# A change to a kernel

A Trainium2 kernel in raw Bass. Each change is traced through the code before it is run; then its result is given, and at the end why.

## The inputs

From the reference program:

~~~python
D_MODEL = 1024
BATCH = 1
SEQ = 512
DEPTH = 1
HEAD_DIM = 64
FOX_HEADS = 6
FOX_WIDTH = FOX_HEADS * HEAD_DIM
POOL_GROUPS = 4
POOL_GROUP_DIM = 64
POOL_WINDOWS = (2, 4, 8, 16)
POOL_WIDTH = POOL_GROUPS * POOL_GROUP_DIM
NSA_HEADS = 6
NSA_KV_HEADS = 2
NSA_REP = NSA_HEADS // NSA_KV_HEADS
NSA_WIDTH = NSA_HEADS * HEAD_DIM
KV_WIDTH = NSA_KV_HEADS * HEAD_DIM
N_BRANCH = 3
CMP_LEN = 32
CMP_STRIDE = 16
CMP_HIDDEN = 256
SEL_BLOCK = 64
SEL_TOPN = 16
WINDOW = 512
FORCE_SCORE = 1.0e4
Q_BLOCK = 128
MIX_WIDTH = FOX_WIDTH + POOL_WIDTH + NSA_WIDTH
IN_SPLITS = (FOX_WIDTH, FOX_WIDTH, FOX_WIDTH, FOX_HEADS, POOL_WIDTH, NSA_WIDTH,
             KV_WIDTH, KV_WIDTH, KV_WIDTH, KV_WIDTH, KV_WIDTH, KV_WIDTH, NSA_HEADS * N_BRANCH)
IN_WIDTH = 3 * FOX_WIDTH + FOX_HEADS + POOL_WIDTH + NSA_WIDTH + 6 * KV_WIDTH + NSA_HEADS * N_BRANCH
MEM_LEN = 256
MEM_HEADS = 4
MEM_HEAD_DIM = D_MODEL // MEM_HEADS
N_GROUPS = 4
EXPERTS_PER_GROUP = 4
FINE_TOP_K = 2
EXPERT_FF = 512
~~~

The reference program's inputs, by name, type and shape:

~~~text
x: float32 [1, 512, 1024]
mem: float32 [1, 256, 1024]
mix_norm_g: float32 [1, 1024]
w_in: float32 [1, 1024, 2584]
fox_forget_b: float32 [1, 6]
pool_w: float32 [1, 4, 64, 64]
pool_scale: float32 [1, 256]
cmp_pe_k: float32 [1, 32, 64]
cmp_pe_v: float32 [1, 32, 64]
cmp_w1_k: float32 [1, 2048, 256]
cmp_w2_k: float32 [1, 256, 64]
cmp_w1_v: float32 [1, 2048, 256]
cmp_w2_v: float32 [1, 256, 64]
nsa_gate_b: float32 [1, 18]
w_out: float32 [1, 1024, 1024]
xattn_norm_g: float32 [1, 1024]
mem_norm_g: float32 [1, 1024]
xattn_wq: float32 [1, 1024, 1024]
xattn_wk: float32 [1, 1024, 1024]
xattn_wv: float32 [1, 1024, 1024]
xattn_wo: float32 [1, 1024, 1024]
ffn_norm_g: float32 [1, 1024]
router_coarse_w: float32 [1, 1024, 4]
router_coarse_b: float32 [1, 4]
router_fine_w: float32 [1, 1024, 16]
router_fine_b: float32 [1, 16]
exp_w_gate: float32 [1, 16, 1024, 512]
exp_w_up: float32 [1, 16, 1024, 512]
exp_w_down: float32 [1, 16, 512, 1024]
final_norm_g: float32 [1024]
~~~

## The kernel

This version passes the check below. Parts that the changes do not touch are left out, as marked.

~~~python
import concourse.bass as bass
from concourse import mybir
from contextlib import ExitStack
F32 = mybir.dt.float32
F32R = mybir.dt.float32r
BF16 = mybir.dt.bfloat16
I32 = mybir.dt.int32
ALU = mybir.AluOpType
ACT = mybir.ActivationFunctionType
AX = mybir.AxisListType
P = 128
D = 1024
KD = D // P
T = 512
NT = T // P
DH = 64
# ... lines 17 to 30 left out
MEM = 256
MT = MEM // P
MEM_H = 4
NEXP = 16
NGRP = 4
PER = 4
FF = 512
KF = FF // P
EPS = 1e-6
ROUT_W = NGRP + NEXP
PIECE = 2048
RAW = 3
SPLIT = 2
# ... lines 44 to 57 left out
def build(nc, A, C, out):
    O = offsets()
    with ExitStack() as ctx:
        def sb(name, shape, dt=F32):
            return ctx.enter_context(nc.sbuf_tensor(name, shape, dt))
        def sem(name):
            return ctx.enter_context(nc.semaphore(name))
        def dram(name, shape, dt=F32):
            return nc.dram_tensor(name, shape, dt, kind="Internal").ap()
        raw = sb("raw", [P, RAW, PIECE])
        whi = sb("whi", [P, SPLIT, PIECE], F32R)
        wlo = sb("wlo", [P, SPLIT, PIECE], F32R)
        ahi = sb("ahi", [P, KD, T], F32R)
# ... lines 71 to 77 stand in the diff
        ident = sb("ident", [P, P])
        bfc = sb("bfc", [P, 5 * P], BF16)
        wsm_hi = sb("wsm_hi", [P, KD, SMALL_W], F32R)
        wsm_lo = sb("wsm_lo", [P, KD, SMALL_W], F32R)
        wrt_hi = sb("wrt_hi", [P, KD, ROUT_W], F32R)
        wrt_lo = sb("wrt_lo", [P, KD, ROUT_W], F32R)
# ... lines 84 to 90 left out
        rbias = sb("rbias", [P, ROUT_W])
# ... lines 92 to 100 left out
        zeroi = sb("zeroi", [P, 1], I32)
        ltok = sb("ltok", [P, NLIST], I32)
        lwt = sb("lwt", [P, NLIST])
        xidx = sb("xidx", [P, 1], I32)
        yidx = sb("yidx", [P, 1], I32)
        yw = sb("yw", [P, 1])
# ... lines 107 to 112 stand in the diff
            n = 1
            for s in shape:
                n *= s
            ap = arena[:, at:at + n]
            if len(shape) == 1:
                return ap, at + n
# ... lines 119 to 136 left out
        X, at = carve(0, NT, D)
# ... lines 138 to 143 left out
        KG = [tok[:, b, :].rearrange("p (g t) -> p g t", g=NSA_G) for b in range(2)]
# ... lines 145 to 151 left out
        rT = work[0:ROUT_W, 2080:2080 + T]
# ... lines 153 to 173 left out
        def cols(w, c0, n):
            return w[:, c0:c0 + n].rearrange("(k p) n -> p k n", p=P)
        win, wout = A["w_in"][0], A["w_out"][0]
        wq, wk, wv, wo = (A[f"xattn_w{c}"][0] for c in "qkvo")
        pieces = []
        groups = []
        KEY = {}
        def piece(key, loads, grps):
            KEY[key] = len(pieces)
            for kind, idx, c0, n, eng in grps:
                groups.append((len(pieces), kind, idx, c0, n, eng))
            pieces.append(loads)
# ... lines 186 to 190 left out
        pair("fq1", win, O["fq"] + 256, O["kcm"])
        two("fk0", win, O["fk"])
        pair("fk1", win, O["fk"] + 256, O["vcm"])
        two("pool", win, O["pool"], "dve")
        two("nq0", win, O["nq"])
        for kv, w in enumerate((A["cmp_w1_k"][0], A["cmp_w1_v"][0])):
            wv_ = w.rearrange("(j p) n -> p j n", p=P)
            for b in range(2):
                piece(f"c{kv}{b}", [(0, wv_[:, 8 * b:8 * b + 8, :])], [("C", 2 * kv + b, 0, 0, None)])
        pair("nq1", win, O["nq"] + 256, O["ksl"])
        piece("fv0", [(0, cols(win, O["fv"], 256))], [("T", t, 0, 256, "act") for t in range(NT)])
        piece("fv1", [(0, cols(win, O["fv"] + 256, P)), (P, cols(win, O["vsl"], P))],
              [("T", t, 0, 256, "act") for t in range(NT)])
        piece("win", [(0, cols(win, O["kwn"], P)), (P, cols(win, O["vwn"], P))],
              [("F", 0, 0, P, "act")] + [("T", t, P, P, "act") for t in range(NT)])
        for b in range(4):
            piece(f"out{b}", [(0, cols(wout, 256 * b, 256))], [("T", t, 0, 256, "dve") for t in range(NT)])
        for b in range(4):
            piece(f"mk{b}", [(0, cols(wk, 256 * b, 256))], [("F", f, f * P, P, "act") for f in range(2)])
        for b in range(4):
            piece(f"mv{b}", [(0, cols(wv, 256 * b, 256))], [("T", t, 0, 256, "act") for t in range(MT)])
# ... lines 212 to 218 stand in the diff
        of_piece = [[g for g, x in enumerate(groups) if x[0] == n] for n in range(ND)]
        raw_need = []
        for n in range(ND):
            before = raw_need[n - RAW] if n >= RAW else 0
            raw_need.append(before + 16 * len(pieces[n]))
        def moe_raw(m):
            i = m % MRAW
            return raw[:, (ND + i) % RAW, :] if i < RAW else raw_x[:, i - RAW, :]
        def moe_full(m):
            i = m % MRAW
            if i < RAW:
                return raw_full[(ND + i) % RAW], raw_need[ND - RAW + i] + 16 * (m // MRAW + 1)
            return rawx_full[i - RAW], 16 * (m // MRAW + 1)
        def moe_split(m):
            i = m % MSPLIT
            if i < SPLIT:
# ... lines 235 to 241 stand in the diff
        for i in range(NT):
            UN += [(i, "c", g, 0) for g in range(NSA_G)] + [(i, "f", h, i + 1) for h in range(FOX_H)]
            UN += [(i, b, h, i + 1) for h in range(NSA_H) for b in "sw"]
        UX = [(i, "x", h, MT) for i in range(NT) for h in range(MEM_H)]
        LAG_T, LAG_V = 3, 5
        class Phase:
            def __init__(self, name, units, col0):
# ... lines 249 to 253 left out
                for x in units:
                    self.sidx.append(n)
# ... lines 256 to 262 left out
                self.pv_done = sem(name + "_pv_done")
# ... lines 264 to 266 left out
                self.ot_lo = sem(name + "_ot_lo")
# ... lines 268 to 279 left out
        PA = Phase("A", UN, 0)
        PX = Phase("X", UX, 72)
        raw_full = [sem(f"raw_full{i}") for i in range(RAW)]
        rawx_full = [sem(f"rawx_full{i}") for i in range(MRAW - RAW)]
        hi_done = sem("hi_done")
        lo_done = sem("lo_done")
        grp_done = sem("grp_done")
        evac = {"act": sem("evac_act"), "dve": sem("evac_dve")}
# ... lines 288 to 302 left out
        ntp_lo = sem("ntp_lo")
# ... lines 304 to 341 left out
        route_mm = sem("route_mm")
        rT_done = sem("rT_done")
        logits_done = sem("logits_done")
# ... lines 345 to 355 left out
        xo_out = sem("xo_out")
# ... lines 357 to 371 left out
        NX, NM, N2, N3, N4 = 0, NT, NT + MT, 2 * NT + MT, 3 * NT + MT
        block = ctx.enter_context(nc.Block())
        def wait_consumed(eng, n):
            eng.wait_ge(grp_done, of_piece[n][-1] + 1)
        @block.sync
        def _(sp):
            def load_piece(n):
                if n >= RAW:
                    sp.wait_ge(lo_done, n - RAW + 1)
                for c0, src in pieces[n]:
                    w = src.shape[2]
                    dst = raw[:, n % RAW, :].rearrange("p (k n) -> p k n", k=KD)[:, :, c0:c0 + w]
                    sp.dma_start(dst, src).then_inc(raw_full[n % RAW], 16)
            x_t = A["x"][0].rearrange("(t p) d -> t p d", p=P)
            m_t = A["mem"][0].rearrange("(t p) d -> t p d", p=P)
            for t in range(NT):
                sp.dma_start(X[:, t, :], x_t[t]).then_inc(x_first[t], 16)
            load_piece(0)
            sp.dma_start(wsm[:, :, 0:FOX_H], cols(win, O["ff"], FOX_H)).then_inc(small_in, 16)
            sp.dma_start(wsm[:, :, FOX_H:SMALL_W], cols(win, O["gate"], 3 * NSA_H)).then_inc(small_in, 16)
            sp.dma_start(wrt[:, :, 0:NGRP], cols(A["router_coarse_w"][0], 0, NGRP)).then_inc(small_in, 16)
            sp.dma_start(wrt[:, :, NGRP:ROUT_W], cols(A["router_fine_w"][0], 0, NEXP)).then_inc(small_in, 16)
# ... lines 394 to 403 left out
            sp.wait_ge(PA.scores_done, PA.sidx[last_fox] + 1)
            for t in range(NT):
                sp.dma_start(X[:, t, :], x_t[t]).then_inc(x_in[t], 16)
            load_piece(KEY["out2"])
            sp.wait_ge(PA.pv_done, len(UN))
# ... lines 409 to 413 left out
            def load_expert(w, e, half_, m):
                src = w[bass.ds(e, 1), :, :].rearrange("e (k p) f -> p (e k) f", p=P)
                if w is wd:
                    src = src[:, :, 512 * half_:512 * half_ + 512]
                else:
                    src = src[:, KF * half_:KF * half_ + KF, :]
                dst = moe_raw(m).rearrange("p (k f) -> p k f", k=KF)
                sp.dma_start(dst, src).then_inc(moe_full(m)[0], 16)
            for m, (w, e) in enumerate(((wg, 0), (wg, 0), (wu, 0), (wu, 0), (wg, 1), (wg, 1))):
                if m < RAW:
                    sp.wait_ge(lo_done, ND + m - RAW + 1)
                else:
                    sp.wait_ge(grp_done, of_piece[KEY["xo0"]][0] + 1)
                load_expert(w, e, m % 2, m)
            for t in range(NT):
                sp.wait_ge(evac["dve"], evacs(of_piece[ND - 1][t], "dve"))
                sp.dma_start(xod[t * P:(t + 1) * P, :], X[:, t, :]).then_inc(xo_out, 16)
                sp.wait_ge(h_done, N3 + t + 1)
                sp.dma_start(h3d[t * P:(t + 1) * P, :], tok[:, 2 + (N3 + t) % 2, :]).then_inc(h3_out[t], 16)
            sp.wait_ge(route_done, 1)
            turns = sp.value_load(etab[0:1, MAXCH:MAXCH + 1], min_val=NEXP - 2, max_val=MAXCH - 3)
            def load_turn(j, loads):
                for i, (w, e) in enumerate(loads):
                    sp.wait_ge(lo_done, 6 * (j - 1) + (ND + i + 1))
# ... lines 438 to 448 left out
            for t in range(NT):
                sp.dma_start(X[:, t, :], xo_t[t]).then_inc(last_in[t], 16)
            for t in range(NT):
                sp.wait_ge(h_done, N4 + t + 1)
# ... lines 453 to 456 left out
        def _(pool):
# ... lines 458 to 478 left out
            for g in range(4):
                lo = DH * (g % 2)
                pool.dma_start(wpool[lo:lo + DH, g // 2, lo:lo + DH], A["pool_w"][0, g]).then_inc(const2_in, 16)
# ... lines 482 to 485 left out
            pool.memset(arena[64:P, 0:qk_end], 0.0).then_inc(rows_zero, 1)
# ... lines 487 to 501 left out
            pool.wait_ge(xo_out, 16 * NT)
            def copy_tokens(dst, c):
                pool.tensor_tensor(dst[0:CHUNK, :], ltok[0:CHUNK, bass.ds(c, 1)], zeroi[0:CHUNK, :], ALU.add).then_inc(steps, 1)
# ... lines 505 to 507 left out
            def pause():
                pool.tensor_tensor(spare[:, 1:2], spare[:, 0:1], spare[:, 0:1], ALU.add).then_inc(steps, 1)
# ... lines 510 to 512 left out
            def add():
                pool.indirect_dma_start(xod, bass.IndirectOffsetOnAxis(ap=yidx[0:CHUNK, :], axis=0),
                                        tok[0:CHUNK, 2, :], None, compute_op=ALU.add).then_inc(y_out, 16)
# ... lines 516 to 541 left out
            add()
# ... lines 543 to 545 left out
            pool.tensor_tensor(spare[:, 1:2], spare[:, 0:1], spare[:, 0:1], ALU.add).then_inc(adds_done, 1)
            for q in range(N4, N4 + NT):
                rms(q)
        @block.scalar
        def _(act):
            a = nc.scalar
            chain = [0]
            def link(ins):
                chain[0] += 1
                ins.then_inc(ach, 1)
                act.wait_ge(ach, chain[0])
            act.dma_start(ident[:, :], C["ident"]).then_inc(ident_in, 16)
            g_mix, g_x, g_m, g_f, g_o = (A[n] for n in ("mix_norm_g", "xattn_norm_g", "mem_norm_g", "ffn_norm_g",
                                                        "final_norm_g"))
# ... lines 560 to 575 stand in the diff
                a.activation(moe_split(m)[0], moe_raw(m), ACT.Copy).then_inc(hi_done, 1)
            def square(q, src, dst=None):
                if q >= 2 and q < N4:
                    act.wait_ge(ntp_done, 2 * (q - 1))
                a.activation(tok[:, 2 + q % 2, :] if dst is None else dst, src, ACT.Square, accum_out=stat[:, 0, q:q + 1]).then_inc(ss_done, 1)
            def norm_hi(q, dst, t):
                for b in range(2):
                    act.wait_ge(ntp_done, 2 * q + b + 1)
                    src = ps[4 + 2 * (q % 2) + b][:, :].rearrange("p (k t) -> p k t", k=4)
                    a.activation(dst[:, 4 * b:4 * b + 4, t * P:(t + 1) * P], src, ACT.Copy).then_inc(ntp_hi, 1)
            def heads_out(dst, h0, bank, scale, last_inc=True):
                a.activation(dst[0:64, h0, :], bank[0:64, :], ACT.Copy, scale=scale)
                return a.activation(dst[0:64, h0 + 1, :], bank[64:128, :], ACT.Copy, scale=scale)
            def compress_in(kv, bank):
                for g in range(NSA_G):
                    a.activation(KG[kv][0:64, g, :], bank[64 * g:64 * g + 64, :], ACT.Copy)
                    ins = a.activation(KG[kv][64:128, g, 0:T - 1], bank[64 * g:64 * g + 64, 1:T], ACT.Copy)
                return ins
            def evacuate(n):
                key = ORDER[n]
                for g in of_piece[n]:
                    _, kind, idx, c0, w, eng = groups[g]
                    if eng != "act":
                        continue
                    act.wait_ge(grp_done, g + 1)
                    b = ps[g % DRING]
                    if key == "fq0":
                        ins = heads_out(Qf, 2 * idx, b, DH ** -0.5)
                    elif key == "fk0":
                        ins = heads_out(Kf, 2 * idx, b, 1.0)
                    elif key in ("fq1", "fk1"):
                        kv = key == "fk1"
                        if idx == 0:
                            ins = heads_out(Kf if kv else Qf, 4, b, 1.0 if kv else DH ** -0.5)
                        else:
                            ins = compress_in(int(kv), b)
                    elif key == "nq0":
                        ins = heads_out(Qn, 2 * idx, b, DH ** -0.5)
                    elif key == "nq1":
                        ins = heads_out(Qn, 4, b, DH ** -0.5) if idx == 0 else heads_out(Ks, 0, b, 1.0)
                    elif key == "fv0":
                        ins = a.activation(Vf[:, idx, 0:256], b[:, 0:256], ACT.Copy)
                    elif key == "fv1":
                        a.activation(Vf[:, idx, 256:384], b[:, 0:P], ACT.Copy)
                        ins = a.activation(Vs[:, idx, :], b[:, P:2 * P], ACT.Copy)
                    elif key == "win":
                        ins = heads_out(Kw, 0, b, 1.0) if kind == "F" else \
                            a.activation(Vw[:, idx, :], b[:, 0:P], ACT.Copy)
                    elif key[:2] == "mk":
                        ins = a.activation(KTm[:, 2 * int(key[2]) + idx, :], b[:, 0:MEM], ACT.Copy)
                    elif key[:2] == "mv":
                        c = 256 * int(key[2])
                        ins = a.activation(Vm[:, idx, c:c + 256], b[:, 0:256], ACT.Copy)
                    else:
                        assert key[:2] == "xq"
                        ins = a.activation(QTx[:, 2 * int(key[2]) + idx, :], b[:, :], ACT.Copy,
                                           scale=(D // MEM_H) ** -0.5)
                    ins.then_inc(evac["act"], 1)
            def split_after(n):
                if n + SPLIT < ND:
                    split(n + SPLIT)
                else:
                    split_expert(n + SPLIT - ND)
            def dense(n):
                evacuate(n)
                if n not in LATE_SPLITS:
                    split_after(n)
# ... lines 643 to 652 left out
            a.activation(wsm_hi[:, :, :], wsm[:, :, :], ACT.Copy).then_inc(sm_hi, 1)
            a.activation(wrt_hi[:, :, :], wrt[:, :, :], ACT.Copy).then_inc(sm_hi, 1)
# ... lines 655 to 661 left out
            a.activation(fhi[0].rearrange("p j m -> p (j m)"), Fb.rearrange("p a b c -> p (a b c)"),
                         ACT.Copy).then_inc(fhi_done, 1)
            dense(2)
            act.wait_ge(cum_mm, 1)
            a.activation(cumr[:, 0, :], ps[5][0:FOX_H, :], ACT.Copy).then_inc(cum_done, 1)
            a.activation(cumr[:, 1, :], ps[5][0:FOX_H, :], ACT.Copy, scale=-1.0).then_inc(cum_done, 1)
            dense(3)
            act.wait_ge(f_done, 2)
            a.activation(fhi[1].rearrange("p j m -> p (j m)"), Fb.rearrange("p a b c -> p (a b c)"),
                         ACT.Copy).then_inc(fhi_done, 1)
            for n in range(4, KEY["out0"]):
                dense(n)
                key = ORDER[n]
                if key in ("c01", "c11"):
                    kv = int(key[1])
                    act.wait_ge(grp_done, of_piece[n][-1] + 1)
# ... lines 678 to 684 left out
                if key == "fv0":
                    act.wait_ge(kv2_mm, 2)
                    act.wait_ge(pad_done, 1)
                    a.activation(Kc[0:64, :, 0:N_CMP], ps[4][0:64, 0:2 * N_CMP].rearrange("p (g c) -> p g c", g=NSA_G),
                                 ACT.Copy).then_inc(kc_done, 1)
# ... lines 690 to 695 left out
            for f in range(2):
                act.wait_ge(mix_mm, f + 1)
                a.activation(ahi[:, 3 + f, :], ps[6 + f][:, :], ACT.Copy, scale=pscale[:, f, :]).then_inc(mix_hi, 1)
            split_after(KEY["win"])
            def attention(ph):
                for k in range(ph.steps):
# ... lines 702 to 711 left out
                    if ph.has(u):
                        i, kind, h, nb = ph.units[u]
                        act.wait_ge(ph.tp_done, u + 1)
                        if u >= len(PTr):
                            act.wait_ge(ph.pv_done, u - len(PTr) + 1)
# ... lines 717 to 719 left out
                    for r, i, fb in ph.rounds(k):
                        act.wait_ge(ph.ot_done, r + 1)
                        src = ph.ot_bank(r)[:, 0:P * len(fb)].rearrange("p (k t) -> p k t", k=len(fb))
# ... lines 723 to 726 left out
            act.dma_start(gbc[:, :], g_m.to_broadcast([P, D])).then_inc(gain_full, 16)
            dense(KEY["out0"])
            for t in range(MT):
                q = NM + t
                act.wait_ge(mem_in[t], 16)
                act.wait_ge(PA.ot_done, 2 * NT)
                square(q, tok[:, t, :])
            dense(KEY["out1"])
            for t in range(MT):
                norm_hi(NM + t, memhi, t)
            act.wait_ge(h_done, NM + MT)
            act.dma_start(gbc[:, :], g_x.to_broadcast([P, D])).then_inc(gain_full, 16)
            dense(KEY["out2"])
            dense(KEY["out3"])
            for t in range(NT):
                act.wait_ge(evac["dve"], evacs(of_piece[KEY["out3"]][t], "dve"))
                square(N2 + t, X[:, t, :])
                dense(KEY["mk0"] + t)
                if t:
                    norm_hi(N2 + t - 1, ahi, t - 1)
            norm_hi(N2 + NT - 1, ahi, NT - 1)
            act.wait_ge(h_done, N3)
# ... lines 749 to 757 stand in the diff
            for t in range(NT):
                act.wait_ge(evac["dve"], evacs(of_piece[ND - 1][t], "dve"))
# ... lines 760 to 767 stand in the diff
            act.dma_start(gbc[:, :], g_o.rearrange("(a n) -> a n", a=1).to_broadcast([P, D])).then_inc(gain_full, 16)
            R = work[:, 0:2048]
            act.wait_ge(r_step, 1)
            a.activation(R[:, 96:112], R[:, 80:96], ACT.Exp).then_inc(r_exp, 1)
            act.wait_ge(r_step, 2)
            a.activation(R[:, 392:396], R[:, 388:392], ACT.Exp).then_inc(r_exp, 1)
            def xg_hi_out(n):
                for b in range(2):
                    act.wait_ge(xg_tp, n + b + 1)
                    a.activation(xghi[:, 4 * b:4 * b + 4, :], ps[2 + b][:, 0:4 * CHUNK].rearrange("p (k t) -> p k t", k=4),
                                 ACT.Copy).then_inc(xg_hi, 1)
# ... lines 779 to 782 left out
            def he_hi_out(n):
                act.wait_ge(he_tp, n)
                a.activation(hehi, ps[6][:, 0:KF * CHUNK].rearrange("p (k t) -> p k t", k=KF), ACT.Copy).then_inc(he_hi, 1)
# ... lines 786 to 821 left out
            for t in range(NT):
                q = N4 + t
                act.wait_ge(last_in[t], 16)
                square(q, X[:, t, :], tok[:, t, :])
        @block.vector
        def _(dve):
# ... lines 828 to 832 left out
                return chain[0]
            def link(ins):
                dve.wait_ge(dch, mark(ins))
            link(v.memset(wpool[:, :, :], 0.0))
            link(v.memset(Vc[0:NSA_R * CMP_PAD, :, :], 0.0))
# ... lines 838 to 845 stand in the diff
                hi, lo = moe_split(m)
                v.tensor_tensor(lo, moe_raw(m), hi.bitcast(F32), ALU.subtract).then_inc(lo_done, 1)
            def norm(q, src, dst=None):
                dve.wait_ge(ss_done, q + 1)
                v.tensor_scalar(stat[:, 1, q:q + 1], stat[:, 0, q:q + 1], 1.0 / D, EPS, ALU.mult, ALU.add)\
                    .then_inc(ms_done, 1)
                dve.wait_ge(rms_done, q + 1)
                v.scalar_tensor_tensor(tok[:, 2 + q % 2, :] if dst is None else dst, src, stat[:, 2, q:q + 1], gbc[:, :],
                                       ALU.mult, ALU.mult).then_inc(h_done, 1)
            def norm_lo(q, dst, hi, t):
                for b in range(2):
                    dve.wait_ge(ntp_hi, 2 * q + b + 1)
                    src = ps[4 + 2 * (q % 2) + b][:, :].rearrange("p (k t) -> p k t", k=4)
                    sl = (slice(None), slice(4 * b, 4 * b + 4), slice(t * P, (t + 1) * P))
                    v.tensor_tensor(dst[sl], src, hi[sl].bitcast(F32), ALU.subtract).then_inc(ntp_lo, 1)
            def pool_tile(f, bank):
                v.tensor_copy(Ub[:, 16:UW], bank[:, :]).then_inc(evac["dve"], 1)
                dve.wait_ge(evac["dve"], f + 1)
                lo_w = POOL_WINDOWS[2 * f]
                src, dst = Ub, Sa
                width = 1
                spans = {}
                while width < POOL_WINDOWS[2 * f + 1]:
# ... lines 869 to 873 left out
                    src, dst = dst, (Sb if dst is Sa else Sa)
# ... lines 875 to 885 left out
            def compress_blocks(kv):
                g_kcm = of_piece[KEY["fq1" if kv == 0 else "fk1"]][1]
                dve.wait_ge(evac["act"], evacs(g_kcm, "act"))
# ... lines 889 to 891 left out
                for g in range(NSA_G):
                    src = KG[kv][:, g, :]
# ... lines 894 to 901 left out
                v.tensor_tensor(flo[kv].rearrange("p j m -> p (j m)"), Fb.rearrange("p a b c -> p (a b c)"),
                                fhi[kv].rearrange("p j m -> p (j m)").bitcast(F32), ALU.subtract).then_inc(flo_done, 1)
            def evacuate(n, only=range(NT)):
                key = ORDER[n]
                for g in of_piece[n]:
                    _, kind, idx, c0, w, eng = groups[g]
                    if idx not in only:
                        continue
                    if eng != "dve":
                        continue
                    dve.wait_ge(grp_done, g + 1)
                    b = ps[g % DRING]
                    if key == "pool":
                        pool_tile(idx, b)
                    else:
                        c = 256 * int(key[-1])
                        if key == "out0":
                            dve.wait_ge(x_in[idx], 16)
                        v.tensor_tensor(X[:, idx, c:c + 256], b[:, 0:256], X[:, idx, c:c + 256], ALU.add)\
                            .then_inc(evac["dve"], 1)
            def split_after(n):
                if n + SPLIT < ND:
                    split(n + SPLIT)
                else:
                    split_expert(n + SPLIT - ND)
            def dense(n):
                evacuate(n)
                if n not in LATE_SPLITS:
                    split_after(n)
# ... lines 931 to 941 left out
            v.tensor_tensor(wsm_lo[:, :, :], wsm[:, :, :], wsm_hi[:, :, :].bitcast(F32), ALU.subtract).then_inc(sm_lo, 1)
            v.tensor_tensor(wrt_lo[:, :, :], wrt[:, :, :], wrt_hi[:, :, :].bitcast(F32), ALU.subtract).then_inc(sm_lo, 1)
# ... lines 944 to 1004 left out
            for f in range(2):
                dve.wait_ge(mix_hi, f + 1)
                v.scalar_tensor_tensor(alo[:, 3 + f, :], ps[6 + f][:, :], pscale[:, f, :],
                                       ahi[:, 3 + f, :].bitcast(F32), ALU.mult, ALU.subtract).then_inc(mix_lo, 1)
            split_after(KEY["win"])
            def attention(ph):
                marks = {}
                for k in range(ph.steps):
# ... lines 1013 to 1026 left out
                    if ph.has(u):
                        i, kind, h, nb = ph.units[u]
                        c = ph.col0 + ph.sidx[u]
                        dve.wait_ge(ph.pv_done, u + 1)
# ... lines 1031 to 1043 left out
                        else:
# ... lines 1045 to 1047 left out
                            v.scalar_tensor_tensor(ot[:, c0:c0 + DH], b[:, 0:DH], coef[:, c:c + 1], ot[:, c0:c0 + DH],
                                                   ALU.mult, ALU.add).then_inc(ph.o_done, 1)
# ... lines 1050 to 1056 left out
                    for r, i, fb in ph.rounds(k):
                        dve.wait_ge(ph.ot_hi, r + 1)
                        src = ph.ot_bank(r)[:, 0:P * len(fb)].rearrange("p (k t) -> p k t", k=len(fb))
                        sl = (slice(None), slice(fb[0], fb[0] + len(fb)), slice(i * P, (i + 1) * P))
                        v.tensor_tensor(alo[sl], src, ahi[sl].bitcast(F32), ALU.subtract).then_inc(ph.ot_lo, 1)
            attention(PA)
            dense(KEY["out0"])
            dve.wait_ge(gain_full, 32)
            for t in range(MT):
                norm(NM + t, tok[:, t, :])
            dense(KEY["out1"])
            for t in range(MT):
                norm_lo(NM + t, memlo, memhi, t)
            dense(KEY["out2"])
            dense(KEY["out3"])
            dve.wait_ge(gain_full, 48)
            for t in range(NT):
                norm(N2 + t, X[:, t, :])
                dense(KEY["mk0"] + t)
                if t:
                    norm_lo(N2 + t - 1, alo, ahi, t - 1)
# ... lines 1078 to 1112 stand in the diff
                link(v.tensor_tensor(e, e, tiew[:, :].unsqueeze(1).to_broadcast(bc4), ALU.mult))
                link(v.tensor_reduce(R[:, at + 16:at + 20], e, AX.X, ALU.max))
                link(v.tensor_tensor(o, e, m.to_broadcast(bc4), ALU.is_equal))
                return o
            og = first_max(Lc, 120, cm)
            fm = R[:, 160:224].rearrange("p (t g e) -> p t g e", t=NT, g=NGRP)
# ... lines 1119 to 1121 left out
            link(v.tensor_reduce(f4, fm.rearrange("p t g e -> p t e g"), AX.X, ALU.add))
            m1 = r3(240, 1)
            link(v.tensor_reduce(R[:, 240:244], f4, AX.X, ALU.max))
            o1 = first_max(f4, 244, m1)
            f4b = r3(288, 4)
            link(v.scalar_tensor_tensor(f4b, o1, -1e30, f4, ALU.mult, ALU.add))
            m2 = r3(304, 1)
            link(v.tensor_reduce(R[:, 304:308], f4b, AX.X, ALU.max))
            o2 = first_max(f4b, 308, m2)
            v.tensor_tensor(R[:, 388:392], R[:, 304:308], R[:, 240:244], ALU.subtract).then_inc(r_step, 1)
# ... lines 1132 to 1136 left out
            v.tensor_tensor(ohb, R[:, 400:464], R[:, 464:528], ALU.add).then_inc(onehot_done, 1)
# ... lines 1138 to 1209 left out
            v.scalar_tensor_tensor(ltok[0:CHUNK, :], none, dummy[0:CHUNK, :], found[:, 0:NLIST], ALU.mult, ALU.add).then_inc(list_done, 1)
# ... lines 1211 to 1213 left out
            def xg_lo_out(n):
                for b in range(2):
                    dve.wait_ge(xg_hi, n + b + 1)
                    v.tensor_tensor(xglo[:, 4 * b:4 * b + 4, :], ps[2 + b][:, 0:4 * CHUNK].rearrange("p (k t) -> p k t", k=4),
                                    xghi[:, 4 * b:4 * b + 4, :].bitcast(F32), ALU.subtract).then_inc(xg_lo, 1)
# ... lines 1219 to 1224 left out
            def he_lo_out(n):
                dve.wait_ge(he_hi, n)
                v.tensor_tensor(helo, ps[6][:, 0:KF * CHUNK].rearrange("p (k t) -> p k t", k=KF), hehi.bitcast(F32),
                                ALU.subtract).then_inc(he_lo, 1)
# ... lines 1229 to 1252 left out
            for t in range(NT):
                norm(N4 + t, X[:, t, :], tok[:, t, :])
        @block.tensor
        def _(pe):
            mm = nc.tensor.matmul
            def three(out_, ahi_, alo_, bhi_, blo_, first, last):
                mm(out_, ahi_, bhi_, start=first, stop=False)
                mm(out_, ahi_, blo_, start=False, stop=False)
# ... lines 1261 to 1268 stand in the diff
                    _, kind, idx, c0, w, eng = groups[g]
                    if kind == "C":
                        kv, b = idx // 2, idx % 2
                        pe.wait_ge(flo_done, kv + 1)
                        for j in range(8):
                            ins = three(ps[6 + kv][0:2 * N_CMP, 0:CMP_HID], fhi[kv][:, 8 * b + j, :],
                                        flo[kv][:, 8 * b + j, :], hi[:, j, :], lo[:, j, :],
                                        b == 0 and j == 0, b == 1 and j == 7)
                        ins.then_inc(grp_done, 1)
                        continue
                    if g >= DRING and groups[g - DRING][5]:
# ... lines 1280 to 1287 stand in the diff
                            ins = three(bank[:, 0:nt], hi[:, k, wc], lo[:, k, wc], xh[:, k, :], xl[:, k, :],
                                        k == 0, k == KD - 1)
                        else:
                            tc = slice(idx * P, (idx + 1) * P)
                            ins = three(bank[:, 0:w], xh[:, k, tc], xl[:, k, tc], hi[:, k, c0:c0 + w],
                                        lo[:, k, c0:c0 + w], k == 0, k == KD - 1)
                    ins.then_inc(grp_done, 1)
            def norm_transposes(q):
                pe.wait_ge(h_done, q + 1)
                if q >= 2:
                    pe.wait_ge(ntp_lo, 2 * (q - 1))
                for b in range(2):
                    for m in range(4):
                        c = (4 * b + m) * P
                        ins = nc.tensor.transpose(ps[4 + 2 * (q % 2) + b][:, m * P:(m + 1) * P],
                                                  tok[:, 2 + q % 2, c:c + P], ident[:, :])
                    ins.then_inc(ntp_done, 1)
            pe.wait_ge(ident_in, 16)
            for t in range(NT):
                norm_transposes(NX + t)
            pe.wait_ge(ntp_lo, 2 * NT)
            dense(0)
            def narrow(bank, w_hi, w_lo, n):
                for k in range(KD):
# ... lines 1312 to 1319 stand in the diff
            narrow(ps[5], wsm_hi, wsm_lo, SMALL_W).then_inc(smallT_mm, 1)
            dense(1)
            pe.wait_ge(zT_done, 1)
            to_tokens(ps[4], zT, SMALL_W).then_inc(small_mm, 1)
            dense(2)
            pe.wait_ge(lf_done, 1)
# ... lines 1326 to 1330 left out
            for n in range(3, KEY["out0"]):
                dense(n)
                if ORDER[n] == "nq1":
# ... lines 1334 to 1371 left out
            def attention(ph):
                for k in range(ph.steps):
                    if ph.score(k):
                        i, kind, h, nb = ph.units[k]
                        s = ph.sidx[k]
                        bank = ps[s % 3]
# ... lines 1378 to 1391 left out
                    if ph.has(u):
                        i, kind, h, nb = ph.units[u]
                        bank = ps[3 + u % 2]
# ... lines 1395 to 1408 left out
                    if ph.has(u):
                        i, kind, h, nb = ph.units[u]
                        bank = ps[5 + u % 2]
# ... lines 1412 to 1430 left out
                        ins.then_inc(ph.pv_done, 1)
                    for r, i, fb in ph.rounds(k):
                        pe.wait_ge(ph.o_done, ph.per * (i + 1))
                        if 0 < r < 2 * NT - 1:
                            pe.wait_ge(ph.ot_lo, r)
# ... lines 1436 to 1439 left out
            pe.wait_ge(evac["act"], evacs(of_piece[KEY["out0"]][0] - 1, "act"))
            pe.wait_ge(evac["dve"], evacs(of_piece[KEY["out0"]][0] - 1, "dve"))
            pe.wait_ge(pc_done, 1)
            pe.wait_ge(cumrow_in, 32)
            attention(PA)
            dense(KEY["out0"])
            dense(KEY["out1"])
            for t in range(MT):
                norm_transposes(NM + t)
            dense(KEY["out2"])
            dense(KEY["out3"])
            pe.wait_ge(ntp_lo, 2 * (NM + MT))
            for t in range(NT):
                dense(KEY["mk0"] + t)
                norm_transposes(N2 + t)
            for n in range(KEY["mv0"], KEY["xo0"]):
                if ORDER[n] == "xq0":
                    pe.wait_ge(ntp_lo, 2 * N3)
# ... lines 1458 to 1473 stand in the diff
                for s in range(t + 1):
                    ins = mm(ps[1][:, NEXP * t:NEXP * (t + 1)], ones if s < t else sut, ohb[:, s, :],
                             start=(s == 0), stop=(s == t))
            ins.then_inc(rank_mm, 1)
            for s in range(NT):
# ... lines 1479 to 1487 left out
            def in_piece(bank, m, half_):
                hi, lo = (x.rearrange("p (k f) -> p k f", k=KF) for x in moe_split(m))
                for k in range(KF):
                    kk = KF * half_ + k
                    ins = three(bank[0:CHUNK, :], xghi[:, kk, :], xglo[:, kk, :], hi[:, k, :], lo[:, k, :],
                                kk == 0, kk == KD - 1)
                ins.then_inc(used, 1)
            def down_piece(bank, m):
                hi, lo = (x.rearrange("p (k f) -> p k f", k=KF) for x in moe_split(m))
# ... lines 1497 to 1515 left out
            for m in range(4):
                pe.wait_ge(lo_done, ND + m + 1)
# ... lines 1518 to 1523 left out
            with pe.Fori(1, turns + 2) as j:
# ... lines 1525 to 1527 left out
                for m in range(2):
                    pe.wait_ge(lo_done, n0 + m)
                    in_piece(ps[0], 4 + m, m)
                pe.wait_ge(he_done, j + 1)
                for m in range(2):
                    pe.wait_ge(lo_done, n0 + 2 + m)
# ... lines 1534 to 1537 left out
                for m in range(2):
                    pe.wait_ge(lo_done, n0 + 4 + m)
# ... lines 1540 to 1543 left out
            for m in range(2):
                pe.wait_ge(lo_done, 6 * turns + (NMP + 7 + m))
# ... lines 1546 to 1576 left out
def kernel(**inputs):
# ... lines 1578 to 1586 left out
    A = {n: give(f"in_{n}", _np.asarray(inputs[n])) for n in _INS}
# ... lines 1588 to 1596 left out
~~~

## The check

Each version is built for the chip and then run in the instruction-level simulator with its race detector on. The run must end, and the outputs must be finite and agree with the reference within bounds. A version can fail by a data race, a semaphore race, a deadlock, NaN or inf, wrong values, a read of memory that it has not written, or a refusal by the build. The simulator fills memory that was never written with NaN and refuses most reads of bytes that still belong to an earlier tile. The race detector takes semaphore waits and drains, with what follows from them, as order. Queue order serves between TensorE's matmuls and transposes, except in the row-tile case below; on another engine it does not order a compute instruction's write after an earlier compute instruction's read, whatever the distance. It also counts as data races, when nothing orders them, two engines on one PSUM bank and 32-partition quadrant, reads included; two matmuls from different row tiles of one tiling mode into one bank and quadrant; and two Pool instructions in which different Q7 cores both read or both write the same 16 partitions, the cores being counted from each operand's start partition. A wait on an engine's compute instruction covers its earlier compute instructions. Most reads of SBUF or PSUM bytes last written under another tensor's name are refused, padding included.

## Change 1, to the kernel above

~~~diff
--- before.py
+++ after.py
@@ -71,7 +71,6 @@
         alo = sb("alo", [P, KD, T], F32R)
         mhi = sb("mhi", [P, KD * MEM], F32R)
         mlo = sb("mlo", [P, KD * MEM], F32R)
-        arena = sb("arena", [P, 15040])
         gbc = sb("gbc", [P, D])
         tok = sb("tok", [P, 4, D])
         work = sb("work", [P, 2624])
@@ -107,6 +106,11 @@
         etab = sb("etab", [P, MAXCH + 1], I32)
         tabs = sb("tabs", [P, MAXCH + 4 + NEXP + NT + NLIST + 2 + CHUNK])
         ps = [ctx.enter_context(nc.psum_tensor(f"ps{i}", [P, 512], F32)) for i in range(8)]
+        with nc.sbuf_tensor("arena", [P, 15040], F32) as arena:
+            pass
+        keep = sb("keep", [P, NT * D + KD * (T + MEM)])
+        xo3_hi = sb("xo3_hi", [P, PIECE], F32R)
+        xo3_lo = sb("xo3_lo", [P, PIECE], F32R)
         h3d = dram("h3d", [T + P, D])
         xod = dram("xod", [T + P, D])
         def carve(at, *shape):
@@ -212,7 +216,11 @@
         for b in range(4):
             two(f"xq{b}", wq, 256 * b)
         for b in range(4):
-            piece(f"xo{b}", [(0, cols(wo, 256 * b, 256))], [("T", t, 0, 256, "dve") for t in range(NT)])
+            piece(f"xo{b}", [(0, cols(wo, 256 * b, 256))], [])
+        XO0 = len(groups)
+        for t in range(NT):
+            for b in range(4):
+                groups.append((KEY[f"xo{b}"], "T", t, 0, 256, "dve"))
         ND = len(pieces)
         NMP = ND + 4
         ORDER = sorted(KEY, key=KEY.get)
@@ -235,7 +243,13 @@
                 return whi[:, (ND + i) % SPLIT, :], wlo[:, (ND + i) % SPLIT, :]
             flat = "p k t -> p (k t)"
             return ahi[:, 0:PIECE // T, :].rearrange(flat), alo[:, 0:PIECE // T, :].rearrange(flat)
-        LATE_SPLITS = (KEY["win"], ND - 2, ND - 1)
+        LATE_SPLITS = (KEY["win"],)
+        def split_of(n):
+            if n == KEY["xo2"]:
+                return mhi[:, :], mlo[:, :]
+            if n == KEY["xo3"]:
+                return xo3_hi[:, :], xo3_lo[:, :]
+            return whi[:, n % SPLIT, :], wlo[:, n % SPLIT, :]
         def evacs(g, eng):
             return sum(x[5] == eng for x in groups[:g + 1])
         UN = []
@@ -560,16 +574,20 @@
             act.dma_start(gbc[:, :], g_mix.to_broadcast([P, D])).then_inc(gain_full, 16)
             def split(n):
                 act.wait_ge(raw_full[n % RAW], raw_need[n])
-                if n >= SPLIT:
+                if n == KEY["xo3"]:
+                    act.wait_ge(PX.pv_done, len(UX))
+                elif n == KEY["xo2"]:
+                    wait_consumed(act, KEY["mv3"])
+                elif n >= SPLIT:
                     wait_consumed(act, n - SPLIT)
-                a.activation(whi[:, n % SPLIT, :], raw[:, n % RAW, :], ACT.Copy).then_inc(hi_done, 1)
+                a.activation(split_of(n)[0], raw[:, n % RAW, :], ACT.Copy).then_inc(hi_done, 1)
             def split_expert(m, j=None):
                 full, need = moe_full(m)
                 act.wait_ge(full, need if j is None else 16 * (j - 1) + need)
                 if m < SPLIT:
                     wait_consumed(act, ND + m - SPLIT)
                 elif m < MSPLIT:
-                    act.wait_ge(route_mm, 1)
+                    act.wait_ge(route_mm, NT)
                 else:
                     free = m - MSPLIT + 1
                     act.wait_ge(used, free if j is None else 6 * (j - 1) + free)
@@ -749,9 +767,9 @@
             act.dma_start(gbc[:, :], g_f.to_broadcast([P, D])).then_inc(gain_full, 16)
             for n in range(KEY["mv0"], KEY["xo0"]):
                 dense(n)
+            split(KEY["xo2"])
             attention(PX)
-            for n in range(KEY["xo0"], ND):
-                dense(n)
+            split(KEY["xo3"])
             act.wait_ge(zero_done, 1)
             act.dma_start(h3d[T:T + P, :], tok[:, 0, :]).then_inc(zero_out, 16)
             act.dma_start(xod[T:T + P, :], tok[:, 0, :]).then_inc(zero_out, 16)
@@ -760,8 +778,8 @@
                 if t >= 2:
                     act.wait_ge(h3_out[t - 2], 16)
                 square(N3 + t, X[:, t, :])
-                if t:
-                    norm_hi(N3 + t - 1, ahi, t - 1)
+                if t + 1 < NT:
+                    norm_hi(N3 + t, ahi, t)
             norm_hi(N3 + NT - 1, ahi, NT - 1)
             split_after(ND - 2)
             split_after(ND - 1)
@@ -838,8 +856,8 @@
             v.memset(Kc[:, :, :], 0.0).then_inc(pad_done, 1)
             def split(n):
                 dve.wait_ge(hi_done, n + 1)
-                v.tensor_tensor(wlo[:, n % SPLIT, :], raw[:, n % RAW, :], whi[:, n % SPLIT, :].bitcast(F32),
-                                ALU.subtract).then_inc(lo_done, 1)
+                hi, lo = split_of(n)
+                v.tensor_tensor(lo, raw[:, n % RAW, :], hi.bitcast(F32), ALU.subtract).then_inc(lo_done, 1)
             def split_expert(m, j=None):
                 n = ND + m + 1
                 dve.wait_ge(hi_done, n if j is None else 6 * (j - 1) + n)
@@ -1078,35 +1096,44 @@
             norm_lo(N2 + NT - 1, alo, ahi, NT - 1)
             for n in range(KEY["mv0"], KEY["xo0"]):
                 dense(n)
+            split(KEY["xo2"])
             attention(PX)
+            split(KEY["xo3"])
             v.memset(tok[:, 0, :], 0.0).then_inc(zero_done, 1)
-            for n in range(KEY["xo0"], ND - 1):
-                dense(n)
+            def xo_out(t, half_):
+                for b in (2 * half_, 2 * half_ + 1):
+                    g = XO0 + 4 * t + b
+                    dve.wait_ge(grp_done, g + 1)
+                    v.tensor_tensor(X[:, t, 256 * b:256 * b + 256], ps[g % 2][:, 0:256], X[:, t, 256 * b:256 * b + 256],
+                                    ALU.add).then_inc(evac["dve"], 1)
+            def logits_out(t):
+                dve.wait_ge(route_mm, t + 1)
+                v.tensor_copy(rT[:, t * P:(t + 1) * P], ps[3][0:ROUT_W, 0:P]).then_inc(rT_done, 1)
             dve.wait_ge(gain_full, 64)
-            evacuate(ND - 1, (0, 1))
-            for t in range(NT):
-                norm(N3 + t, X[:, t, :])
-                if t + 2 < NT:
-                    evacuate(ND - 1, (t + 2,))
+            for t in range(NT):
+                xo_out(t, 0)
                 if t:
                     norm_lo(N3 + t - 1, alo, ahi, t - 1)
+                xo_out(t, 1)
+                norm(N3 + t, X[:, t, :])
+                if t:
+                    logits_out(t - 1)
             norm_lo(N3 + NT - 1, alo, ahi, NT - 1)
+            logits_out(NT - 1)
             R = work[:, 0:2048]
             def r3(at, c, t=NT):
                 return R[:, at:at + t * c].rearrange("p (t c) -> p t c", t=t)
-            split_after(ND - 2)
-            split_after(ND - 1)
             L = r3(0, ROUT_W)
-            dve.wait_ge(route_mm, 1)
-            v.tensor_copy(rT, ps[3][0:ROUT_W, :]).then_inc(rT_done, 1)
-            dve.wait_ge(logits_done, 1)
-            link(v.tensor_tensor(L, ps[0][:, 0:NT * ROUT_W].rearrange("p (t c) -> p t c", t=NT),
+            dve.wait_ge(logits_done, NT)
+            link(v.tensor_tensor(L, ps[2][:, 0:NT * ROUT_W].rearrange("p (t c) -> p t c", t=NT),
                                  rbias[:, :].unsqueeze(1).to_broadcast([P, NT, ROUT_W]), ALU.add))
             Lc, Lf = L[:, :, 0:NGRP], L[:, :, NGRP:]
             sh, ex, cm = r3(80, 4), r3(96, 4), r3(112, 1)
             link(v.tensor_reduce(R[:, 112:116], Lc, AX.X, ALU.max))
             bc4 = [P, NT, 4]
             v.tensor_tensor(sh, Lc, cm.to_broadcast(bc4), ALU.subtract).then_inc(r_step, 1)
+            split_after(ND - 2)
+            split_after(ND - 1)
             def first_max(src, at, top):
                 e, m, o = r3(at, 4), r3(at + 16, 1), r3(at + 20, 4)
                 link(v.tensor_tensor(e, src, top.to_broadcast(bc4), ALU.is_equal))
@@ -1261,8 +1288,7 @@
                 return mm(out_, alo_, bhi_, start=False, stop=last)
             def dense(n):
                 pe.wait_ge(lo_done, n + 1)
-                hi = whi[:, n % SPLIT, :].rearrange("p (k n) -> p k n", k=KD)
-                lo = wlo[:, n % SPLIT, :].rearrange("p (k n) -> p k n", k=KD)
+                hi, lo = (x.rearrange("p (k n) -> p k n", k=KD) for x in split_of(n))
                 mem = ORDER[n][:2] in ("mk", "mv")
                 xh, xl, nt = (memhi, memlo, MEM) if mem else (ahi, alo, T)
                 for g in of_piece[n]:
@@ -1280,8 +1306,8 @@
                         e = groups[g - DRING][5]
                         pe.wait_ge(evac[e], evacs(g - DRING, e))
                     bank = ps[g % DRING]
-                    if ORDER[n] in ("out0", "xo0"):
-                        pe.wait_ge((PA if ORDER[n] == "out0" else PX).ot_lo, 2 * (idx + 1))
+                    if ORDER[n] == "out0":
+                        pe.wait_ge(PA.ot_lo, 2 * (idx + 1))
                     for k in range(KD):
                         if kind == "F":
                             wc = slice(c0, c0 + P)
@@ -1312,8 +1338,8 @@
                     ins = three(bank[0:n, 0:T], w_hi[:, k, :], w_lo[:, k, :], ahi[:, k, :], alo[:, k, :],
                                 k == 0, k == KD - 1)
                 return ins
-            def to_tokens(bank, src, n):
-                for t in range(NT):
+            def to_tokens(bank, src, n, tiles=range(NT)):
+                for t in tiles:
                     ins = nc.tensor.transpose(bank[:, t * n:(t + 1) * n], src[:, t * P:(t + 1) * P], ident[0:n, 0:n])
                 return ins
             pe.wait_ge(sm_lo, 1)
@@ -1458,16 +1484,44 @@
                 dense(n)
             pe.wait_ge(evac["act"], evacs(of_piece[KEY["xo0"]][0] - 1, "act"))
             attention(PX)
-            for n in range(KEY["xo0"], ND):
-                dense(n)
-            for t in range(NT):
-                norm_transposes(N3 + t)
-            pe.wait_ge(ntp_lo, 2 * N4)
+            def xo_tile(t):
+                pe.wait_ge(PX.ot_lo, 2 * (t + 1))
+                tc = slice(t * P, (t + 1) * P)
+                for b in range(4):
+                    g = XO0 + 4 * t + b
+                    if t and b == 2:
+                        norm_transposes(N3 + t - 1)
+                    pe.wait_ge(lo_done, KEY[f"xo{b}"] + 1)
+                    if g >= XO0 + 2:
+                        pe.wait_ge(evac["dve"], evacs(g - 2, "dve"))
+                    hi, lo = (x.rearrange("p (k n) -> p k n", k=KD) for x in split_of(KEY[f"xo{b}"]))
+                    for k in range(KD):
+                        ins = three(ps[g % 2][:, 0:256], ahi[:, k, tc], alo[:, k, tc], hi[:, k, :], lo[:, k, :],
+                                    k == 0, k == KD - 1)
+                    ins.then_inc(grp_done, 1)
+            def route_tile(t):
+                pe.wait_ge(ntp_lo, 2 * (N3 + t + 1))
+                if t:
+                    pe.wait_ge(rT_done, t)
+                tc = slice(t * P, (t + 1) * P)
+                for k in range(KD):
+                    ins = three(ps[3][0:ROUT_W, 0:P], wrt_hi[:, k, :], wrt_lo[:, k, :], ahi[:, k, tc], alo[:, k, tc],
+                                k == 0, k == KD - 1)
+                ins.then_inc(route_mm, 1)
+            def logits_tile(t):
+                pe.wait_ge(rT_done, t + 1)
+                to_tokens(ps[2], rT, ROUT_W, (t,)).then_inc(logits_done, 1)
             pe.wait_ge(sm_lo, 2)
-            pe.wait_ge(evac["dve"], evacs(len(groups) - 1, "dve"))
-            narrow(ps[3], wrt_hi, wrt_lo, ROUT_W).then_inc(route_mm, 1)
-            pe.wait_ge(rT_done, 1)
-            to_tokens(ps[0], rT, ROUT_W).then_inc(logits_done, 1)
+            for t in range(NT):
+                xo_tile(t)
+                if t:
+                    route_tile(t - 1)
+                if t > 1:
+                    logits_tile(t - 2)
+            logits_tile(NT - 2)
+            norm_transposes(N3 + NT - 1)
+            route_tile(NT - 1)
+            logits_tile(NT - 1)
             pe.wait_ge(onehot_done, 1)
             ohb = work[:, 2048:2080].bitcast(BF16).rearrange("p (t e) -> p t e", t=NT)
             for t in range(NT):
~~~

### Trace

1. Hunks, in order.
- H1: `arena = sb("arena", [P, 15040])` leaves the ExitStack.
- H2: `arena` is allocated after `ps` in a `with` block that closes at once. `keep`, `xo3_hi` and `xo3_lo` are allocated next.
- H3: the `xo` pieces get no groups. Sixteen groups are appended tile-major from `XO0`.
- H4: `LATE_SPLITS` shrinks. `split_of` maps xo2 to `mhi/mlo` and xo3 to `xo3_hi/lo`.
- H5: ACT `split` gets new waits (`PX.pv_done`, mv3 consumed). `route_mm` need becomes NT.
- H6: ACT splits xo2 before `attention(PX)` and xo3 after it.
- H7: ACT `norm_hi(N3 + t)` moves into the same trip.
- H8: DVE `split` uses `split_of`.
- H9: DVE gains `xo_out` (ps[0], ps[1]) and `logits_out` (ps[3]). Logits come from ps[2], and `split_after` moves later.
- H10 to H12: PE uses `split_of`, drops the xo0 wait, and `to_tokens` takes `tiles`.
- H13: PE gains `xo_tile`, `route_tile` and `logits_tile`.

2. Layout after H2. The `with ...: pass` frees the 15040 words of `arena`, while `carve` still slices `arena[:, at:at + n]`. `keep` has 4·1024 + 8·(512+256) = 4096 + 6144 = 10240 words. If allocation reuses the freed start, `xo3_hi` covers arena words 10240..12288 and `xo3_lo` 12288..14336. The sum 14336 is below 15040, so SBUF use does not grow. `keep` is sized for X (4096), QTx (4096) and KTm (2048). Whether the builder accepts a freed handle and places `keep` there is not shown.

3. Aliasing of xo3 with arena. Question: is the overlapped part of the arena still live? The carves in lines 138 to 151 are left out, so the holder of words 10240..14336 is not printed. Vm (2·1024 words) is the plausible tenant, read by the PV matmuls of phase X. ACT's write waits `act.wait_ge(PX.pv_done, len(UX))`, which covers all PE work through the last PV. DVE's write to `xo3_lo` waits `hi_done` ≥ n+1, which follows from it. Each tensor is written in full under its own name before a read: DVE reads `xo3_hi` after `hi_done`, and PE reads both after `lo_done` ≥ KEY["xo3"]+1. Later arena-name users of those words, if any, are defined in left-out lines.

4. `of_piece` with the new group order. For xo_b it is [XO0+b, XO0+4+b, XO0+8+b, XO0+12+b]. `of_piece[ND - 1][t]` = XO0+4t+3, the last group of tile t. So `evacs(of_piece[ND - 1][t], "dve")` on ACT and SP covers all four column blocks of X[:, t]. SP's `of_piece[KEY["xo0"]][0] + 1` = XO0+1 is unchanged. `split_expert(0)` waits on xo2's last group XO0+14, and `split_expert(1)` on XO0+15. Slot ND%2 held xo0, whose last group is XO0+12, and the other slot held xo1, whose last group is XO0+13. Both are covered.

5. Count order of `hi_done` and `lo_done`. ACT's `dense(xq2)` splits xo0 and `dense(xq3)` splits xo1. Then come `split(xo2)` and `split(xo3)`, so increments stay in piece order. DVE follows the same sequence. The raw slot for xo2 needs `lo_done` ≥ xq3+1, and the slot for xo3 needs xo0's lo. Both come before phase X. The SP lines issuing these loads (409 to 413) are left out.

6. xo2 in `mhi/mlo`. The size is KD·MEM = 2048 = PIECE. By name, `memhi/memlo` view these tensors and are read by the mk and mv matmuls. The write waits `wait_consumed(act, KEY["mv3"])`, and mv3 is the last `mem` piece. DVE's `norm_lo(NM+t)` read of `memhi` precedes those matmuls through `ntp_lo` ≥ 2·(NM+MT). Both earlier readers are thus ordered. Whether phase X reuses `mhi` as scratch lies in left-out lines.

7. Deadlock run, with N3 = 10.
- PE `xo_tile(0)` runs groups 0..3. Groups 2 and 3 wait for evacuations 0 and 1 by DVE `xo_out(0,0)`.
- DVE runs `xo_out(0,1)` and then `norm(10)`, which needs ACT `square(10)`. That waits for evac of group 3, already given, and `ntp_done` ≥ 18, from earlier.
- ACT then blocks in `norm_hi(10)` on `ntp_done` 21 and 22.
- PE `xo_tile(1)` runs groups 4 and 5, then `norm_transposes(10)` (`h_done` ≥ 11). ACT proceeds.
- DVE runs `xo_out(1,0)` and `norm_lo(10)`, so `ntp_lo` = 22. Then `xo_out(1,1)` and `norm(11)`.
- PE `route_tile(0)` needs `ntp_lo` ≥ 22, which is met. DVE's `logits_out(0)` comes after `norm(11)`, which does not depend on the route.
- At t = 2, `square(12)` waits `h3_out[0]`, which SP gives after `h_done` ≥ 11.
- At t = 3, PE transposes q = 12 inside `xo_tile(3)`, then runs `route_tile(2)` (`rT_done` ≥ 2) and `logits_tile(1)`.
- `logits_tile(2)` needs `rT_done` ≥ 3. DVE gives it after `norm(13)`, whose square needs `ntp_done` ≥ 24, long met. Then come transposes 13, `norm_lo(13)`, route 3 and logits 3.
No cycle appears.

8. `ahi/alo` reuse. `norm_hi(N3+t)` overwrites the token columns of tile t. Their readers are the matmuls of `xo_tile(t)`, issued on PE before `norm_transposes(N3+t)`, whose `ntp_done` ACT waits on. A wait on a PE instruction covers its earlier ones. DVE's attention reads of `ahi` for tile t are covered by `pe.wait_ge(PX.ot_lo, 2 * (t + 1))`, upstream of those transposes.

9. PSUM against phase X. The score banks are ps[s%3]. `xo_tile(0)` writes ps[0] after PE has issued all of attention(PX). Its final PV depends on the exponentials of all scores through waits in left-out lines. The same bank use existed through `ps[g % DRING]`, but the printed text does not show the last reader of each score bank. A further question is `ot_bank` of tile 3 being read while tile 0 is projected. Groups g ≥ XO0+2 wait for `evac["dve"]`, which DVE increments after all its attention instructions, including the final `ot_lo` after `ot_hi`. Only groups 0 and 1 (ps[0], ps[1]) are exposed, and `ot_bank` is not printed.

10. ps[3] and ps[2]. `route_tile(0)` follows a wait on DVE's later `ntp_lo`, which covers attention readers. Later trips wait `rT_done` ≥ t before rewriting ps[3]. Each group starts with `start=True`. ps[2] receives four fp32 transposes of 20 columns at 0, 20, 40 and 60. The Trainium skill's page "PSUM — Partial Sum Buffer" states that `first_mm` clears bits and not data, so earlier tiles survive. DVE reads ps[2] only after `logits_done` ≥ 4, and ACT does not touch it in that window. ps[4..7] reuse is guarded by `ntp_lo` ≥ 2(q−1).

11. `rT` and `R`. `rT` lies at work columns 2080..2592, disjoint from `R` at 0..2048. Attention use of `work` ended before `route_mm` ≥ 1.

12. Moved DVE `split_after`. It now follows `r_step` 1 and waits `hi_done` for expert pieces 0 and 1. ACT issues these before `act.wait_ge(r_step, 1)`, so they do not depend on it. `r_step` 2 comes later on DVE and ACT waits for it afterwards. `route_mm` ≥ NT guards the expert split into `ahi` against all four route tiles.

13. Weighing. The printed waits form no cycle and order each new write after its printed readers. The riskiest access is ACT's write of `xo3_hi` onto freed arena bytes, closed by `act.wait_ge(PX.pv_done, len(UX))`. The remaining risks are a later arena-name read of those words and the builder's handling of the freed handle, and neither is shown. The forecast is a pass.

Verdict before the run: it passes the check (chance of passing: 62 in 100).

### Result

The version passed the check.

## Why change 1 passed

A near version failed with a data race:

~~~text
PsumBankConflict: PSUM bank conflict (core 0): DVE READ(ps3) and the earlier PE WRITE(ps3) both use PSUM bank 3, partitions 0-31, and nothing orders them: the earlier instruction is PE instruction #2879 and engine DVE is only synchronized with PE instructions through #2878.
Prior Instruction I-6732 :  PE Matmult wait:S[rT_done]>=1 out=[dt.float32@ps3_set+256:[[512, 128], [1, 20]]] in=[dt.float32@ident_set:[[128, 20], [1, 20]], dt.float32@work_set+2080:[[2624, 20], [1, 128]]] start_tensor_calc=True stop_tensor_calc=True is_transpose=True tile_size=(32, 128) tile_position=(0, 0)  update:S[logits_done]++1
[cut]
~~~

From that version to this one:

~~~diff
--- before.py
+++ after.py
@@ -1105,5 +1105,5 @@
                     g = XO0 + 4 * t + b
                     dve.wait_ge(grp_done, g + 1)
-                    v.tensor_tensor(X[:, t, 256 * b:256 * b + 256], ps[g % 3][:, 0:256], X[:, t, 256 * b:256 * b + 256],
+                    v.tensor_tensor(X[:, t, 256 * b:256 * b + 256], ps[g % 2][:, 0:256], X[:, t, 256 * b:256 * b + 256],
                                     ALU.add).then_inc(evac["dve"], 1)
             def logits_out(t):
@@ -1126,5 +1126,5 @@
             L = r3(0, ROUT_W)
             dve.wait_ge(logits_done, NT)
-            link(v.tensor_tensor(L, ps[3][:, 256:256 + NT * ROUT_W].rearrange("p (t c) -> p t c", t=NT),
+            link(v.tensor_tensor(L, ps[2][:, 0:NT * ROUT_W].rearrange("p (t c) -> p t c", t=NT),
                                  rbias[:, :].unsqueeze(1).to_broadcast([P, NT, ROUT_W]), ALU.add))
             Lc, Lf = L[:, :, 0:NGRP], L[:, :, NGRP:]
@@ -1493,9 +1493,9 @@
                         norm_transposes(N3 + t - 1)
                     pe.wait_ge(lo_done, KEY[f"xo{b}"] + 1)
-                    if g >= XO0 + 3:
-                        pe.wait_ge(evac["dve"], evacs(g - 3, "dve"))
+                    if g >= XO0 + 2:
+                        pe.wait_ge(evac["dve"], evacs(g - 2, "dve"))
                     hi, lo = (x.rearrange("p (k n) -> p k n", k=KD) for x in split_of(KEY[f"xo{b}"]))
                     for k in range(KD):
-                        ins = three(ps[g % 3][:, 0:256], ahi[:, k, tc], alo[:, k, tc], hi[:, k, :], lo[:, k, :],
+                        ins = three(ps[g % 2][:, 0:256], ahi[:, k, tc], alo[:, k, tc], hi[:, k, :], lo[:, k, :],
                                     k == 0, k == KD - 1)
                     ins.then_inc(grp_done, 1)
@@ -1511,5 +1511,5 @@
             def logits_tile(t):
                 pe.wait_ge(rT_done, t + 1)
-                to_tokens(ps[3][:, 256:512], rT, ROUT_W, (t,)).then_inc(logits_done, 1)
+                to_tokens(ps[2], rT, ROUT_W, (t,)).then_inc(logits_done, 1)
             pe.wait_ge(sm_lo, 2)
             for t in range(NT):
~~~

The most fragile place is PSUM, where PE and DVE now interleave per tile. The message gives the rule, and the Trainium skill's page "PSUM — Partial Sum Buffer" agrees: two engines on one bank and 32-partition quadrant collide even at disjoint columns.

The near version put the logits transposes in `ps[3][:, 256:512]`, the bank that `route_tile` fills at `ps[3][0:ROUT_W, 0:P]`. I-6732 (`ps3_set+256`, `rT_done>=1`) is `logits_tile(0)`. PE issues it directly after `route_tile(1)`, whose last matmul raises `route_mm` to 2. The DVE reader is cut from the message; the only printed DVE read of ps[3] left unordered against that transpose is `logits_out(1)`. It waits only `dve.wait_ge(route_mm, t + 1)`, which matches synchronization through #2878, and reads partitions 0 to 19 while #2879 writes the same bank.

In this version `to_tokens(ps[2], rT, ROUT_W, (t,))` moves the transposes to a bank that DVE reads only after `dve.wait_ge(logits_done, NT)`. ps[3] then alternates between `route_mm` and `pe.wait_ge(rT_done, t)`. Freeing ps[2] required the projection ring to shrink to `ps[g % 2]`, guarded by `evacs(g - 2, "dve")`. Behaviour on the chip: not run.

The trace in hindsight. Step 10 decided it: ps[3] is rewritten only after `rT_done` ≥ t, and ps[2] is read only after `logits_done` ≥ 4. That separation is what the near version lacked. The last step ranked the `xo3_hi` write as riskiest, not the banks. Steps 2, 3, 5, 6 and 9 rested on left-out lines, and Vm as tenant in step 3 was a guess that stays unconfirmed. The pass settles the builder's acceptance of the freed `arena` handle and, for the simulator only, later reads of the aliased words and the exposure of ps[0] and ps[1] for groups XO0 and XO0+1.

To carry over. When a change interleaves PE writes with DVE or ACT reads per tile, list for each PSUM bank and quadrant every PE write issued after the instruction the reader waits on; disjoint columns in one bank do not separate them.
